# A change to a kernel

A Trainium2 kernel in Tile. Each change is traced through the code before it is run; then its result is given, and at the end why.

## The reference

~~~python
import jax, jax.numpy as jnp
from jax import lax
import numpy as np
D_MODEL = 1024
BATCH = 1
SEQ = 1024
DEPTH = 1
CHUNK = 64
HEAD_DIM = 64
RWKV_WIDTH = D_MODEL // 2
RWKV_HEADS = RWKV_WIDTH // HEAD_DIM
SC_WIDTH = D_MODEL // 4
SC_KERNEL = 3
CF_WIDTH = D_MODEL // 4
CF_KERNEL = 31
MIX_WIDTH = RWKV_WIDTH + SC_WIDTH + CF_WIDTH
IN_WIDTH = 3 * RWKV_WIDTH + 3 * SC_WIDTH + 2 * CF_WIDTH
DECAY_RANK = 64
ICLR_RANK = 64
GATE_RANK = 128
FFN_HIDDEN = ((8 * D_MODEL + 3 * 256 - 1) // (3 * 256)) * 256
NORM_EPS = 1e-6
LN_EPS = 1e-5
GN_EPS = 64e-5
kernel_name = "hymba_rwkv7_shortconv_conformer_trunk"
def rms_norm(x, g):
    x32 = x.astype(jnp.float32)
    y = x32 * lax.rsqrt(jnp.mean(x32 * x32, axis=-1, keepdims=True) + NORM_EPS)
    return (y * g.astype(jnp.float32)).astype(x.dtype)
def layer_norm(x, g, b):
    x32 = x.astype(jnp.float32)
    mu = jnp.mean(x32, axis=-1, keepdims=True)
    var = jnp.mean(jnp.square(x32 - mu), axis=-1, keepdims=True)
    y = (x32 - mu) * lax.rsqrt(var + LN_EPS)
    return (y * g.astype(jnp.float32) + b.astype(jnp.float32)).astype(x.dtype)
def token_shift(u):
    return jnp.pad(u[:, :-1], ((0, 0), (1, 0), (0, 0)))
def causal_dwconv(u, w):
    k_width, ch = w.shape
    return lax.conv_general_dilated(
        u, w[:, None, :].astype(u.dtype), window_strides=(1,), padding=[(k_width - 1, 0)],
        dimension_numbers=("NWC", "WIO", "NWC"), feature_group_count=ch)
def rwkv7_scan(r, w, k, v, a_vec, b_vec):
    xs = tuple(jnp.moveaxis(t, 1, 0) for t in (r, w, k, v, a_vec, b_vec))
    def step(S, inp):
        r_t, w_t, k_t, v_t, a_t, b_t = inp
        sa = jnp.einsum("bhij,bhj->bhi", S, a_t)
        S = S * w_t[:, :, None, :] + sa[..., None] * b_t[:, :, None, :] + v_t[..., None] * k_t[:, :, None, :]
        y = jnp.einsum("bhij,bhj->bhi", S, r_t)
        return S, y
    bsz, _, nh, nd = r.shape
    s0 = jnp.zeros((bsz, nh, nd, nd), jnp.float32)
    _, ys = lax.scan(step, s0, xs)
    return jnp.moveaxis(ys, 0, 1)
def rwkv7_group(h, rkv, mu_rkv, mu_wag, w0, w1, w2, a0, a1, a2, g1, g2, k_k, k_a, r_k, lnx_g, lnx_b):
    bsz, seq, _ = h.shape
    rkv = rkv + (token_shift(rkv) - rkv) * mu_rkv
    r, k, v = jnp.split(rkv, 3, axis=-1)
    dh = token_shift(h) - h
    xw = h + dh * mu_wag[0]
    xa = h + dh * mu_wag[1]
    xg = h + dh * mu_wag[2]
    w_log = -jax.nn.softplus(-(w0 + jnp.tanh(xw @ w1) @ w2).astype(jnp.float32)) - 0.5
    decay = jnp.exp(-jnp.exp(w_log))
    a = jax.nn.sigmoid((a0 + (xa @ a1) @ a2).astype(jnp.float32))
    g = jax.nn.sigmoid(xg @ g1) @ g2
    hs = lambda t: t.reshape(bsz, seq, RWKV_HEADS, HEAD_DIM)
    hp = lambda p: p.reshape(RWKV_HEADS, HEAD_DIM).astype(jnp.float32)
    r32, k32, v32 = (hs(t).astype(jnp.float32) for t in (r, k, v))
    a_h, w_h = hs(a), hs(decay)
    kk = k32 * hp(k_k)
    kk = kk / jnp.maximum(jnp.sqrt(jnp.sum(kk * kk, axis=-1, keepdims=True)), 1e-12)
    k32 = k32 * (1.0 + (a_h - 1.0) * hp(k_a))
    y = rwkv7_scan(r32, w_h, k32, v32, -kk, kk * a_h)
    mu = jnp.mean(y, axis=-1, keepdims=True)
    var = jnp.mean(jnp.square(y - mu), axis=-1, keepdims=True)
    y = (y - mu) * lax.rsqrt(var + GN_EPS)
    y = y * hp(lnx_g) + hp(lnx_b)
    bonus = jnp.sum(r32 * k32 * r_k.astype(jnp.float32), axis=-1, keepdims=True) * v32
    y = (y + bonus).reshape(bsz, seq, RWKV_WIDTH).astype(h.dtype)
    return y * g
def shortconv_group(sc_in, conv_w):
    gate_b, gate_c, u = jnp.split(sc_in, 3, axis=-1)
    return gate_b * causal_dwconv(gate_c * u, conv_w)
def conformer_group(cf_in, conv_w, conv_b, ln_g, ln_b):
    val, gate = jnp.split(cf_in, 2, axis=-1)
    u = val * jax.nn.sigmoid(gate)
    u = causal_dwconv(u, conv_w) + conv_b
    return jax.nn.silu(layer_norm(u, ln_g, ln_b))
def setup_inputs(seed: int = 0) -> dict:
    key = jax.random.key(seed)
    ks = iter(jax.random.split(key, 40))
    nrm = lambda shape, s: jax.random.normal(next(ks), shape, jnp.float32) * s
    unif = lambda shape: jax.random.uniform(next(ks), shape, jnp.float32)
    L = DEPTH
    return {
        "x": nrm((BATCH, SEQ, D_MODEL), 1.0),
        "w_in": nrm((L, D_MODEL, IN_WIDTH), D_MODEL ** -0.5),
        "mu_rkv": unif((L, 3 * RWKV_WIDTH)),
        "mu_wag": unif((L, 3, D_MODEL)),
        "w0": nrm((L, RWKV_WIDTH), 0.5),
        "w1": nrm((L, D_MODEL, DECAY_RANK), D_MODEL ** -0.5),
        "w2": nrm((L, DECAY_RANK, RWKV_WIDTH), 0.5 * DECAY_RANK ** -0.5),
        "a0": nrm((L, RWKV_WIDTH), 0.5),
        "a1": nrm((L, D_MODEL, ICLR_RANK), D_MODEL ** -0.5),
        "a2": nrm((L, ICLR_RANK, RWKV_WIDTH), 0.5 * ICLR_RANK ** -0.5),
        "g1": nrm((L, D_MODEL, GATE_RANK), D_MODEL ** -0.5),
        "g2": nrm((L, GATE_RANK, RWKV_WIDTH), GATE_RANK ** -0.5),
        "k_k": 0.85 + nrm((L, RWKV_WIDTH), 0.05),
        "k_a": 1.0 + nrm((L, RWKV_WIDTH), 0.05),
        "r_k": nrm((L, RWKV_HEADS, HEAD_DIM), 0.1),
        "lnx_g": 1.0 + nrm((L, RWKV_WIDTH), 0.05),
        "lnx_b": nrm((L, RWKV_WIDTH), 0.01),
        "sc_conv_w": nrm((L, SC_KERNEL, SC_WIDTH), SC_KERNEL ** -0.5),
        "cf_conv_w": nrm((L, CF_KERNEL, CF_WIDTH), CF_KERNEL ** -0.5),
        "cf_conv_b": nrm((L, CF_WIDTH), 0.01),
        "cf_ln_g": 1.0 + nrm((L, CF_WIDTH), 0.05),
        "cf_ln_b": nrm((L, CF_WIDTH), 0.01),
        "w_o": nrm((L, MIX_WIDTH, D_MODEL), MIX_WIDTH ** -0.5),
        "w_gate": nrm((L, D_MODEL, FFN_HIDDEN), D_MODEL ** -0.5),
        "w_up": nrm((L, D_MODEL, FFN_HIDDEN), D_MODEL ** -0.5),
        "w_down": nrm((L, FFN_HIDDEN, D_MODEL), FFN_HIDDEN ** -0.5),
        "pre_mix_g": 1.0 + nrm((L, D_MODEL), 0.05),
        "post_mix_g": 1.0 + nrm((L, D_MODEL), 0.05),
        "pre_ffn_g": 1.0 + nrm((L, D_MODEL), 0.05),
        "post_ffn_g": 1.0 + nrm((L, D_MODEL), 0.05),
    }
def reference(x, w_in, mu_rkv, mu_wag, w0, w1, w2, a0, a1, a2, g1, g2, k_k, k_a, r_k,
              lnx_g, lnx_b, sc_conv_w, cf_conv_w, cf_conv_b, cf_ln_g, cf_ln_b, w_o,
              w_gate, w_up, w_down, pre_mix_g, post_mix_g, pre_ffn_g, post_ffn_g):
    split_at = (3 * RWKV_WIDTH, 3 * RWKV_WIDTH + 3 * SC_WIDTH)
    for l in range(DEPTH):
        h = rms_norm(x, pre_mix_g[l])
        proj = h @ w_in[l]
        rkv, sc_in, cf_in = jnp.split(proj, split_at, axis=-1)
        y_rwkv = rwkv7_group(h, rkv, mu_rkv[l], mu_wag[l], w0[l], w1[l], w2[l], a0[l], a1[l], a2[l],
                             g1[l], g2[l], k_k[l], k_a[l], r_k[l], lnx_g[l], lnx_b[l])
        y_sc = shortconv_group(sc_in, sc_conv_w[l])
        y_cf = conformer_group(cf_in, cf_conv_w[l], cf_conv_b[l], cf_ln_g[l], cf_ln_b[l])
        mix = jnp.concatenate([y_rwkv, y_sc, y_cf], axis=-1) @ w_o[l]
        x = x + rms_norm(mix, post_mix_g[l])
        h2 = rms_norm(x, pre_ffn_g[l])
        f = (jax.nn.silu(h2 @ w_gate[l]) * (h2 @ w_up[l])) @ w_down[l]
        x = x + rms_norm(f, post_ffn_g[l])
    return x
_drawn_inputs = setup_inputs
def setup_inputs(seed=0):
    import zlib
    import numpy as np
    out = dict(_drawn_inputs(seed))
    spreads = {}
    factors = {'k_k': 64.0,
     'lnx_b': 21.553,
     'cf_conv_b': 7.924,
     'cf_ln_g': 2.705,
     'cf_ln_b': 22.234,
     'w1': 3.142,
     'w2': 3.128,
     'k_a': 3.255,
     'lnx_g': 4.107}
    for name, (base, spread) in spreads.items():
        noise = np.random.default_rng([zlib.crc32(name.encode()), seed]).standard_normal(out[name].shape)
        drawn = base * np.exp(spread * noise) if base else spread * noise
        out[name] = __import__('jax').numpy.asarray(drawn.astype(out[name].dtype))
    for name, factor in factors.items():
        out[name] = (out[name] * factor).astype(out[name].dtype)
    return out
~~~

## The kernel

This version passes the check below. Parts that the changes do not touch are left out, as marked.

~~~python
import math
from contextlib import ExitStack
import concourse.bass as bass
import concourse.tile as tile
from concourse import mybir
from concourse._compat import with_exitstack
F32 = mybir.dt.float32
F32R = mybir.dt.float32r
AF = mybir.ActivationFunctionType
ALU = mybir.AluOpType
AX = mybir.AxisListType
PSUM = bass.MemoryType.PSUM
DRAM = bass.MemoryType.DRAM
T = 1024
D = 1024
H = 512
NH = T // H
KT = D // 128
HID = 2816
NHID = HID // 128
KAP = math.exp(-0.5)
C_ID, C_TRI, C_BONES, C_CEN, C_LN = 0, 128, 256, 384, 512
C_MSTR, C_MINC, C_MOFF, C_I64, C_TT0, C_BIND, C_BM, C_MSEL = 640, 704, 768, 832, 896, 1152, 1154, 1156
C_N = 1158
FILL = 0.45
WB = 4
LOW = 0
V_MU, V_A0, V_KK, V_KA, V_RK, V_LG, V_LB = 0, 12, 16, 20, 24, 28, 32
V_SC, V_CFW, V_CFB, V_CFG, V_CFLB, V_PRE, V_PREF, V_WAG = 36, 42, 104, 106, 108, 110, 118, 126
V_N = 150
@with_exitstack
def tile_hymba_trunk(ctx, tc, x, w_in, vecs, w_l, w2a, a2, g2, w_o, w_gate, w_up, w_down,
                     gains, consts, out):
    nc = tc.nc
    te, ve, sc, gp, sy = nc.tensor, nc.vector, nc.scalar, nc.gpsimd, nc.sync
    cp = ctx.enter_context(tc.tile_pool(name="const", bufs=1))
    dr = ctx.enter_context(tc.tile_pool(name="scratch", bufs=1, space=DRAM))
    tp = ctx.enter_context(tc.tile_pool(name="acts", bufs=2))
    wp = ctx.enter_context(tc.tile_pool(name="weights", bufs=2))
    mp = ctx.enter_context(tc.tile_pool(name="work", bufs=1))
    sp = ctx.enter_context(tc.tile_pool(name="small", bufs=3))
    pA = ctx.enter_context(tc.tile_pool(name="pA", bufs=2, space=PSUM))
    pB = ctx.enter_context(tc.tile_pool(name="pB", bufs=4, space=PSUM))
    pS = ctx.enter_context(tc.tile_pool(name="pS", bufs=1, space=PSUM))
    cst = cp.tile([128, C_N], F32, name="cst")
    sy.dma_start(out=cst, in_=consts)
    vec = cp.tile([128, V_N], F32, name="vec")
    sy.dma_start(out=vec, in_=vecs)
    neg_half = cp.tile([128, 1], F32, name="neg_half")
    gp.memset(neg_half, -0.5)
    ident = cst[:, C_ID:C_ID + 128]
    def v1(col):
        return vec[:, col:col + 1]
    RING = {"e": 4, "ez": 4, "ld": 5, "am": 3, "AT": 1, "bv": 3, "sh": 2,  "RT": 3, "Vtok": 3, "Lo": 2, "Atok": 2,
            "Td": 1, "Nb": 1, "ZA": 4, "AKB": 2, "KB": 1, "Mg": 1, "yz": 1, "QM": 1, "Ac": 1, "Tc": 1, "tm": 1, "TT": 2}
    def wt(name, tag, shape, dtype=F32):
        return mp.tile(shape, dtype, name=name, tag=tag, bufs=RING[tag])
    ycat = dr.tile([D, T], F32, name="ycat")
    x1d = dr.tile([T, D], F32, name="x1d")
    mixd = [[[dr.tile([128, H], F32, name=f"mix{g}_{p}_{h}") for h in range(NH)] for p in range(4)] for g in range(5)]
    sgd = [dr.tile([H, 512], F32, name=f"sgd{h}") for h in range(NH)]
    def split(raw, hi, lo):
        sc.copy(hi, raw)
        ve.tensor_tensor(out=lo, in0=raw, in1=hi.bitcast(F32), op=ALU.subtract)
    def wsplit(raw, shape):
        hi = wp.tile(shape, F32R, name="whi", tag="whi", bufs=WB)
        lo = wp.tile(shape, F32R, name="wlo", tag="wlo", bufs=WB)
        split(raw, hi, lo)
        return hi, lo
    def weight(src):
        parts = []
        with tc.high_priority():
            for q in range(2):
                raw = wp.tile([128, 4, 128], F32, name="wraw", tag="wraw", bufs=3)
                sy.dma_start(out=raw, in_=src[:, 4 * q:4 * q + 4, :])
                parts.append(wsplit(raw, [128, 4, 128]))
        return parts
    def mm_unit(ps, w, act, stop=True):
        for k in range(KT):
            hi, lo = w[k // 4]
            mm3(ps, hi[:, k % 4, :], lo[:, k % 4, :], act[:, 0, k, :], act[:, 1, k, :], k == 0, stop and k == KT - 1)
            yield 0.65
    def mm3(ps, lhi, llo, rhi, rlo, start, stop):
        te.matmul(ps, lhsT=lhi, rhs=rhi, start=start, stop=False)
        te.matmul(ps, lhsT=lhi, rhs=rlo, start=False, stop=False)
        te.matmul(ps, lhsT=llo, rhs=rhi, start=False, stop=stop)
    def rsqrt_rows(pool, ssq, n, name):
        var = pool.tile([128, 1], F32, name=name + "v", tag="rsv")
        ve.tensor_scalar(out=var, in0=ssq, scalar1=1.0 / n, scalar2=1e-6, op0=ALU.mult, op1=ALU.add)
        rs = pool.tile([128, 1], F32, name=name + "r", tag="rsr")
        gp.tensor_tensor(out=rs, in0=var, in1=neg_half, op=ALU.pow)
        return rs
    def transpose_split(rows, gcol, hi, lo):
        for k in range(KT):
            pt = pB.tile([128, H], F32, name="pt", tag="b")
            for j in range(4):
                te.transpose(pt[:, j * 128:(j + 1) * 128], rows[j][:, k * 128:(k + 1) * 128], ident)
            sc.activation(hi[:, k, :], pt, AF.Copy, scale=v1(gcol + k))
            ve.scalar_tensor_tensor(out=lo[:, k, :], in0=pt, scalar=v1(gcol + k), in1=hi[:, k, :].bitcast(F32),
                                    op0=ALU.mult, op1=ALU.subtract)
    hT = []
    for h in range(NH):
        rows = []
        for j in range(4):
            t0 = h * H + j * 128
            xt = wt("xt", ("KB", "Mg", "QM")[(4 * h + j) % 3], [128, D])
            sy.dma_start(out=xt, in_=x[t0:t0 + 128, :])
            xs = wt("xs", "ZA" if h == 0 else ("AKB", "AKB", "yz", "QM")[j], [128, D])
            ssq = sp.tile([128, 1], F32, name="ssq", tag="ssq")
            sc.activation(xs, xt, AF.Square, accum_out=ssq)
# ... lines 111 to 113 left out
        hh = tp.tile([128, 2, KT, H], F32R, name="hT", tag="T")
        transpose_split(rows, V_PRE, hh[:, 0], hh[:, 1])
        hT.append(hh)
    def t2(name, tag="e", w=H):
        return wt(name, tag, [128, w])
    def yz(name, shape):
        return wt(name, "yz", shape)
    def pb(name):
        return pB.tile([128, H], F32, name=name, tag="b")
    omu = mp.tile([128, 12], F32, name="omu")
    ve.tensor_scalar(out=omu, in0=vec[:, V_MU:V_MU + 12], scalar1=-1.0, scalar2=1.0, op0=ALU.mult, op1=ALU.add)
    oka = mp.tile([128, 4], F32, name="oka")
    ve.tensor_scalar(out=oka, in0=vec[:, V_KA:V_KA + 4], scalar1=-1.0, scalar2=1.0, op0=ALU.mult, op1=ALU.add)
    def unit(w, h, name, box):
        ps = pA.tile([128, H], F32, name=name, tag="a")
        yield from mm_unit(ps, w, hT[h])
        box.append(ps)
    def shift_tile(name, prev, n, tag="sh"):
        t = t2(name, tag, H + n)
        if prev is None:
            gp.memset(t[:, 0:n], 0.0)
        else:
            gp.tensor_copy(out=t[:, 0:n], in_=prev[:, H:H + n])
        return t
    def row_rstd(sqs, rhs, nrhs, scale, eps, name, floor=False, tag="e"):
        pn = pS.tile([128, 4, nrhs], F32, name=name + "p", tag="s")
        for j in range(4):
            for q, sq in enumerate(sqs):
                te.matmul(pn[:, j, :], lhsT=sq[:, j * 128:(j + 1) * 128], rhs=rhs,
                          start=(q == 0), stop=(q == len(sqs) - 1))
        va = sp.tile([128, 4, nrhs], F32, name=name + "v", tag="va")
        if floor:
            ve.tensor_scalar(out=va, in0=pn, scalar1=eps, scalar2=None, op0=ALU.max)
        else:
            ve.tensor_scalar(out=va, in0=pn, scalar1=scale, scalar2=eps, op0=ALU.mult, op1=ALU.add)
        rs = sp.tile([128, 4, nrhs], F32, name=name + "r", tag="rs")
        gp.tensor_tensor(out=rs, in0=va, in1=neg_half.unsqueeze(2).to_broadcast([128, 4, nrhs]), op=ALU.pow)
        rx = t2(name + "x", tag)
        gp.tensor_copy(out=rx.rearrange("p (j q c) -> p j q c", j=4, q=nrhs),
                       in_=rs.unsqueeze(3).to_broadcast([128, 4, nrhs, 128 // nrhs]))
        return rx
    def bcast_rows(rx, name):
        pr = pb(name)
        for j in range(4):
            te.transpose(pr[:, j * 128:(j + 1) * 128], rx[:, j * 128:(j + 1) * 128], ident)
        return pr
    cfa = [[None, None], [None, None]]
    def cf_group(i):
        vals = []
        wv = weight(w_in[18 + i])
        for h in range(NH):
            box = []
            yield from unit(wv, h, "pv", box)
            t = t2("cfv", "am")
            sc.copy(t, box[0])
            vals.append(t)
        wg = weight(w_in[20 + i])
        u = None
        for h in range(NH):
# ... lines 173 to 177 left out
            u = mp.tile([128, H + 30], F32, name="cfu", tag=("ZA", "AKB")[i], bufs=RING[("ZA", "AKB")[i]])
# ... lines 179 to 184 left out
    def cf_taps(i, h, u):
        acc = t2("cfa", "ld")
        ve.tensor_scalar(out=acc, in0=u[:, 0:H], scalar1=v1(V_CFW + i * 31), scalar2=v1(V_CFB + i),
                         op0=ALU.mult, op1=ALU.add)
        for q in range(1, 31):
            ve.scalar_tensor_tensor(out=acc, in0=u[:, q:q + H], scalar=v1(V_CFW + i * 31 + q), in1=acc,
                                    op0=ALU.mult, op1=ALU.add)
            yield
        cfa[i][h] = acc
    taps = []
    def tap():
        while taps:
            if next(taps[0], 1) is None:
                return
            taps.pop(0)
    def cf_units():
        for i in range(2):
            yield from cf_group(i)
    def cf_norm(h):
        pm = pb("cfm")
        for i in range(2):
            te.matmul(pm, lhsT=cst[:, C_LN:C_LN + 128], rhs=cfa[i][h], start=(i == 0), stop=(i == 1))
        sqs = []
        for i in range(2):
# ... lines 209 to 212 left out
            sqs.append(sq)
        pr = bcast_rows(row_rstd(sqs, cst[:, C_LN:C_LN + 2], 2, 1.0, 1e-5, "cfr"), "cfb")
        for i in range(2):
            xc = cfa[i][h]
# ... lines 217 to 223 left out
    def lora():
        w2s = wt("w2s", "AT", [65, 512])
        sy.dma_start(out=w2s, in_=w2a)
        a2s = wt("a2s", "Td", [128, 512])
        sy.dma_start(out=a2s[64:128, :], in_=a2)
        g2s = wt("g2s", "Lo", [128, 512])
        sy.dma_start(out=g2s, in_=g2)
        for j in range(2):
            raw = wt("lraw", "yz", [128, KT, 128])
            sy.dma_start(out=raw, in_=w_l[j])
            wb = wt("lwb", "Mg", [128, KT, 128])
            wag = vec[:, V_WAG:V_WAG + 24].rearrange("p (m k) -> p m k", m=3)
            parts = [(0, 0, 64), (1, 64, 128)] if j == 0 else [(2, 0, 128)]
            for m, a, b in parts:
                gp.tensor_tensor(out=wb[:, :, a:b], in0=raw[:, :, a:b],
                                 in1=wag[:, m, :].unsqueeze(2).to_broadcast([128, KT, b - a]), op=ALU.mult)
            wa = raw
            gp.tensor_tensor(out=wa, in0=raw, in1=wb, op=ALU.subtract)
            sh = []
            for src in (wb, wa):
                ws = [wsplit(src[:, 4 * q:4 * q + 4, :], [128, 4, 128]) for q in range(2)]
                for h in range(NH):
                    box = []
                    yield from unit(ws, h, "pl", box)
                    if src is wb:
                        t = shift_tile("lsh", sh[0] if h else None, 1, "ez")
                        sc.copy(t[:, 1:H + 1], box[0])
                        sh.append(t)
                        continue
                    z = t2("lz", "am")
                    ve.tensor_tensor(out=z, in0=box[0], in1=sh[h][:, 0:H], op=ALU.add)
                    if j == 0:
                        zw = wt("zw", "am", [65, H])
                        gp.memset(zw[64:65, :], 1.0)
                        sc.activation(zw[0:64, :], z[0:64, :], AF.Tanh)
                        for q in range(4):
                            pw = pb("pw")
                            te.matmul(pw, lhsT=zw[:, q * 128:(q + 1) * 128], rhs=w2s, start=True, stop=True)
                            o = t2("sgo", "ez")
                            sc.activation(o, pw, AF.Sigmoid)
                            gp.dma_start(out=sgd[h][q * 128:(q + 1) * 128, :], in_=o)
                        for p in range(4):
                            pa_ = pb("pa_")
                            te.matmul(pa_, lhsT=a2s[64:128, p * 128:(p + 1) * 128], rhs=z[64:128, :],
                                      start=True, stop=True)
                            o = t2("ao", "ez")
                            sc.activation(o, pa_, AF.Sigmoid, bias=v1(V_A0 + p))
                            gp.dma_start(out=mixd[3][p][h], in_=o)
                    else:
                        sc.activation(z, z, AF.Sigmoid)
                        for p in range(4):
                            pg = pb("pg")
                            te.matmul(pg, lhsT=g2s[:, p * 128:(p + 1) * 128], rhs=z, start=True, stop=True)
                            o = t2("go", "ez")
                            sc.copy(o, pg)
                            gp.dma_start(out=mixd[4][p][h], in_=o)
    def rkv_units(p):
        for g in (1, 0, 2):
# ... lines 282 to 284 left out
            for h in range(NH):
# ... lines 286 to 288 left out
                prev = raw
                sc.copy(raw[:, 1:H + 1], box[0])
                t = t2("pm", "am")
                sc.activation(t, box[0], AF.Copy, scale=omu[:, col:col + 1])
                m = t2("m", "am")
                ve.scalar_tensor_tensor(out=m, in0=raw[:, 0:H], scalar=v1(V_MU + col), in1=t,
                                        op0=ALU.mult, op1=ALU.add)
                gp.dma_start(out=mixd[g][p][h], in_=m)
                yield 0.65
    def sc_units(i):
        cv = []
        w = weight(w_in[14 + i])
        for h in range(NH):
            box = []
            yield from unit(w, h, "psc", box)
            cc = t2("scc", "am")
            sc.copy(cc, box[0])
            cv.append(cc)
        w = weight(w_in[16 + i])
        u = None
        for h in range(NH):
# ... lines 310 to 316 left out
            for q in (1, 2):
                ve.scalar_tensor_tensor(out=acc, in0=u[:, q:q + H], scalar=v1(wc + q), in1=acc,
                                        op0=ALU.mult, op1=ALU.add)
        w = weight(w_in[12 + i])
        for h in range(NH):
# ... lines 322 to 325 left out
    state = {}
    hs = [slice(0, 64), slice(64, 128)]
    mstr = cst[:, C_MSTR:C_MSTR + 64].unsqueeze(1).unsqueeze(1).to_broadcast([128, 4, 2, 64])
    minc = cst[:, C_MINC:C_MINC + 64].unsqueeze(1).unsqueeze(1).to_broadcast([128, 4, 2, 64])
    def tt4(j):
        return slice(j * 128, (j + 1) * 128)
    def c64(t):
        return t.rearrange("p (c t) -> p c t", t=64)
    class Unit:
        def __init__(self, p, h):
            self.p, self.h = p, h
            self.pc = slice(p * 128, (p + 1) * 128)
        def ld(self, name, src, tag="ld"):
            t = t2(name, tag)
            sy.dma_start(out=t, in_=src)
            return t
        def s0(self):
            p, h = self.p, self.h
            self.sg = t2("sg", "ld")
            sy.dma_start(out=self.sg.rearrange("p (j c) -> p j c", j=4),
                         in_=sgd[h].rearrange("(j p) c -> p j c", p=128)[:, :, self.pc])
            self.k = self.ld("k", mixd[1][p][h])
            self.a = self.ld("a", mixd[3][p][h])
            self.r = self.ld("r", mixd[0][p][h])
            self.v = self.ld("v", mixd[2][p][h])
        def s1(self):
            p, h = self.p, self.h
            sg, k, a, r, v = self.sg, self.k, self.a, self.r, self.v
            RT = self.RT = t2("RT", "RT")
            pcu = pb("pcu")
            for j in range(4):
                te.matmul(pcu[:, tt4(j)], lhsT=sg[:, tt4(j)], rhs=cst[:, C_TRI:C_TRI + 128],
                          start=True, stop=True)
            sq = t2("sq")
            sc.activation(sq, k, AF.Square, scale=v1(V_KK + p))
            E = self.E = sp.tile([128, 8, 65], F32, name="E", tag="E", bufs=1)
            gp.memset(E[:, :, 0:1], 1.0)
            sc.activation(E[:, :, 1:65], pcu.rearrange("p (c t) -> p c t", t=64), AF.Exp, scale=-KAP)
            En = t2("En")
            sc.activation(En, pcu, AF.Exp, scale=KAP)
            yield 2.0
            rx = row_rstd([sq], cst[:, C_BIND:C_BIND + 2], 2, 1.0, 1e-24, "kn", floor=True)
            t1 = t2("t1")
            sc.activation(t1, a, AF.Identity, scale=v1(V_KA + p), bias=oka[:, p:p + 1])
            kp = t1
            gp.tensor_tensor(out=kp, in0=k, in1=t1, op=ALU.mult)
            ve.tensor_tensor(out=c64(RT), in0=c64(r), in1=E[:, :, 1:65], op=ALU.mult)
            yield 2.0
            KB = self.KB = wt("KB", "KB", [128, 2, H])
            ve.tensor_tensor(out=KB[:, 0, :], in0=kp, in1=En, op=ALU.mult)
            bn = t2("bn")
            ve.scalar_tensor_tensor(out=bn, in0=r, scalar=v1(V_RK + p), in1=kp, op0=ALU.mult, op1=ALU.mult)
            Pc = self.Pc = sp.tile([128, 8], F32, name="Pc", tag="Pc")
            gp.tensor_copy(out=Pc, in_=E[:, :, 64])
            yield 3.0
            prn = bcast_rows(rx, "prn")
            kk = t2("kk")
            ve.scalar_tensor_tensor(out=kk, in0=k, scalar=v1(V_KK + p), in1=prn, op0=ALU.mult, op1=ALU.mult)
            pbn = pb("pbn")
            te.matmul(pbn, lhsT=cst[:, C_BONES:C_BONES + 128], rhs=bn, start=True, stop=True)
            AT = self.AT = t2("AT", "AT")
            ve.scalar_tensor_tensor(out=c64(AT), in0=c64(kk), scalar=-1.0, in1=E[:, :, 0:64],
                                    op0=ALU.mult, op1=ALU.mult)
            gp.tensor_tensor(out=kk, in0=kk, in1=a, op=ALU.mult)
            ve.tensor_tensor(out=KB[:, 1, :], in0=kk, in1=En, op=ALU.mult)
            bv = self.bv = t2("bv", "bv")
            ve.tensor_tensor(out=bv, in0=pbn, in1=v, op=ALU.mult)
            Vtok = self.Vtok = wt("Vtok", "Vtok", [128, 4, 2, 64])
            pt = pb("ptv")
            for q in range(4):
                te.matmul(pt[:, tt4(q)], lhsT=v[:, tt4(q)], rhs=cst[:, C_CEN:C_CEN + 128], start=True, stop=True)
            sc.copy(Vtok.rearrange("p a b c -> p (a b c)"), pt)
            yield 1.0
        def s2(self):
            AT, KB, RT = self.AT, self.KB, self.RT
            AKB = self.AKB = wt("AKB", "AKB", [128, 2, 4, 2, 64])
            pss = [pb("pab"), pb("pab")]
            for c in range(8):
                for jh in range(2):
                    te.matmul(pss[jh][hs[c % 2], (c // 2) * 128:(c // 2 + 1) * 128],
                              lhsT=AT[hs[jh], c * 64:(c + 1) * 64],
                              rhs=KB[hs[jh], :, c * 64:(c + 1) * 64], start=True, stop=True)
            for jh in range(2):
                ve.tensor_tensor(out=AKB[:, jh], in0=pss[jh].rearrange("p (a b c) -> p a b c", a=4, b=2), in1=mstr,
                                 op=ALU.mult)
            yield 0
            Ac = wt("Ac", "Ac", [128, 8, 32])
            Ac2 = wt("Ac2", "Tc", [128, 8, 32])
            AB = AKB.rearrange("p j c q s -> p (j c) q s")[:, :, 1, :]
            ms = lambda b: cst[:, C_MSEL + b:C_MSEL + b + 1].unsqueeze(2).to_broadcast([128, 8, 32])
            gp.tensor_tensor(out=Ac, in0=AB[:, :, 0:32], in1=ms(0), op=ALU.mult)
            gp.tensor_tensor(out=Ac2, in0=AB[:, :, 32:64], in1=ms(1), op=ALU.mult)
            gp.tensor_tensor(out=Ac, in0=Ac, in1=Ac2, op=ALU.add)
            Mg = self.Mg = wt("Mg", "Mg", [128, 32, 32])
            ve.transpose(out=Mg.rearrange("p t s -> p s t"),
                         in_=Ac.rearrange("p n s -> p s n").unsqueeze(3).to_broadcast([128, 32, 8, 4]))
            gp.memset(Mg.rearrange("p t s -> p (t s)")[:, 0:1024:33], 1.0)
            TT = self.TT = wt("TT", "TT", [128, 8, 32])
            gp.tensor_copy(out=TT.rearrange("p a b -> p (a b)"), in_=cst[:, C_TT0:C_TT0 + 256])
            yield 0
            Lo = self.Lo = wt("Lo", "Lo", [128, 2, 4, 64])
            gp.tensor_tensor(out=Lo.rearrange("p j c s -> p (j c) s"), in0=AB,
                             in1=cst[:, C_MOFF:C_MOFF + 64].unsqueeze(1).to_broadcast([128, 8, 64]), op=ALU.mult)
            ZA = self.ZA = [wt("ZA", "ZA", [128, 4, 2, 128]) for _ in range(2)]
            pss = [pb("prb"), pb("prb")]
            for c in range(8):
                for z in range(2):
                    o = (c // 2) * 128 + z * 64
                    for jh in range(2):
                        te.matmul(pss[jh][hs[c % 2], o:o + 64], lhsT=KB[hs[jh], 1 - z, c * 64:(c + 1) * 64],
                                  rhs=RT[hs[jh], c * 64:(c + 1) * 64], start=True, stop=True)
            for jh in range(2):
                ve.tensor_tensor(out=ZA[jh][:, :, :, 0:64], in0=pss[jh].rearrange("p (a b c) -> p a b c", a=4, b=2),
                                 in1=minc, op=ALU.mult)
            yield 0
            Atok = self.Atok = wt("Atok", "Atok", [128, 4, 2, 64])
            pt = pb("pta")
            for q in range(4):
                te.transpose(pt[:, tt4(q)], AT[:, tt4(q)], ident)
            sc.copy(Atok.rearrange("p a b c -> p (a b c)"), pt)
            for z, src in ((0, 1), (1, 0)):
                pt = pb("ptz")
                for q in range(4):
                    te.transpose(pt[:, tt4(q)], KB[:, src, tt4(q)], ident)
                pv = pt.rearrange("p (a b c) -> p a b c", a=4, b=2)
                for jh in range(2):
                    sc.copy(ZA[jh][:, :, z, 64:128], pv[:, :, jh, :])
            yield 0
        def s3(self):
            Mg, TT = self.Mg, self.TT
            tm = wt("tm", "tm", [128, 8, 32])
            for t in range(1, 32):
                ni = t // 4 + 1
                ve.tensor_tensor(out=tm[:, 0:ni, 0:t + 1], in0=TT[:, 0:ni, 0:t + 1],
                                 in1=Mg[:, t, 0:t + 1].unsqueeze(1).to_broadcast([128, ni, t + 1]), op=ALU.mult)
                ve.tensor_reduce(out=TT[:, 0:ni, t:t + 1], in_=tm[:, 0:ni, 0:t + 1], axis=AX.X, op=ALU.add)
                if t % 2 == 0:
                    yield 1.0
            Tc = wt("Tc", "Tc", [128, 8, 32])
            ve.transpose(out=Tc.rearrange("p n (i q) -> p i n q", q=4), in_=TT.rearrange("p a b -> p (a b)"))
            Td = self.Td = wt("Td", "Td", [128, 2, 4, 64])
            gp.tensor_tensor(out=Td.rearrange("p j c (b s) -> p (j c) b s", b=2),
                             in0=Tc.unsqueeze(2).to_broadcast([128, 8, 2, 32]),
                             in1=cst[:, C_MSEL:C_MSEL + 2].unsqueeze(1).unsqueeze(3).to_broadcast([128, 8, 2, 32]),
                             op=ALU.mult)
            yield 3.0
        def apply(self, lhs, rhs, name):
            res = []
            for jh in range(2):
                ps = pb(name)
                for c in range(8):
                    te.matmul(ps[hs[c % 2], (c // 2) * 128:(c // 2 + 1) * 128],
                              lhsT=lhs(jh, c // 2, hs[c % 2]), rhs=rhs(jh, c // 2, hs[c % 2]),
                              start=True, stop=True)
                res.append(ps.rearrange("p (a b) -> p a b", a=4))
            return res
        def s4(self):
            Td, ZA, Lo, AKB, RT, Atok, Vtok = self.Td, self.ZA, self.Lo, self.AKB, self.RT, self.Atok, self.Vtok
            Y1 = yz("Y1", [128, 2, 4, 128])
            for jh, ps in enumerate(self.apply(lambda j, c, s: Td[s, j, c, :],
                                               lambda j, c, s: ZA[j][s, c, 0, :], "py1")):
                sc.copy(Y1[:, jh], ps)
            yield 1.3
            for jh, ps in enumerate(self.apply(lambda j, c, s: Lo[s, j, c, :],
                                               lambda j, c, s: Y1[s, j, c, :], "pz2")):
                ve.tensor_tensor(out=ZA[jh][:, :, 0, :], in0=ps, in1=ZA[jh][:, :, 0, :], op=ALU.add)
            yield 1.3
            Z = yz("Z", [128, 2, 4, 128])
            for jh, ps in enumerate(self.apply(lambda j, c, s: Td[s, j, c, :],
                                               lambda j, c, s: ZA[j][s, c, 0, :], "pz")):
                sc.copy(Z[:, jh], ps)
            yield 1.3
            for jh, ps in enumerate(self.apply(lambda j, c, s: AKB[s, j, c, 0, :],
                                               lambda j, c, s: Z[s, j, c, :], "ppk")):
                ve.tensor_tensor(out=ZA[jh][:, :, 1, :], in0=ps, in1=ZA[jh][:, :, 1, :], op=ALU.add)
            yield 0.6
            QM = self.QM = wt("QM", "QM", [128, 2, 4, 2, 64])
            i64 = cst[:, C_I64:C_I64 + 64].unsqueeze(1).to_broadcast([128, 4, 64])
            rt = RT.rearrange("p (a b c) -> p a b c", a=4, b=2)
            pss = [pb("pqm"), pb("pqm")]
            for q in range(4):
                for jh in range(2):
                    for c2 in range(2):
                        te.matmul(pss[c2][hs[jh], tt4(q)], lhsT=Atok[hs[c2], q, jh, :], rhs=Z[hs[c2], jh, q, :],
                                  start=True, stop=True)
            for c2 in range(2):
                pv = pss[c2].rearrange("p (a b c) -> p a b c", a=4, b=2)
                ve.tensor_tensor(out=QM[:, c2, :, 0, :], in0=pv[:, :, 0, :], in1=rt[:, :, c2, :], op=ALU.add)
                ve.tensor_tensor(out=QM[:, c2, :, 1, :], in0=pv[:, :, 1, :], in1=i64, op=ALU.add)
            yield 1.3
            yield 1.3
            Nb = self.Nb = wt("Nb", "Nb", [128, 4, 2, 64])
            Yb = self.Yb = t2("Yb", "ez")
            for c2 in range(2):
                ps = pb("pny")
                for q in range(4):
                    for jh in range(2):
                        te.matmul(ps[hs[jh], q * 64:(q + 1) * 64], lhsT=ZA[jh][hs[c2], q, 1, 64:128],
                                  rhs=Vtok[hs[c2], q, jh, :], start=True, stop=True)
                        te.matmul(ps[hs[jh], 256 + q * 64:256 + (q + 1) * 64], lhsT=Vtok[hs[c2], q, jh, :],
                                  rhs=ZA[jh][hs[c2], q, 1, 0:64], start=True, stop=True)
                sc.copy(Nb[:, :, c2, :], ps[:, 0:256].rearrange("p (a b) -> p a b", a=4))
                sc.copy(Yb.rearrange("p (a b c) -> p a b c", a=4, b=2)[:, :, c2, :],
                        ps[:, 256:512].rearrange("p (a b) -> p a b", a=4))
            yield 1.3
        def s6(self):
            p, h, QM, Pc, Nb = self.p, self.h, self.QM, self.Pc, self.Nb
            if h == 0:
                S = sp.tile([128, 64], F32, name="S", tag="S", bufs=2)
                gp.memset(S, 0.0)
            else:
                S = state[p]
            pya = pS.tile([128, H], F32, name="pya", tag="ya", bufs=1)
            for c in range(8):
                q = c // 2
                yc = slice(c * 64, (c + 1) * 64)
                ps = pS.tile([128, 64], F32, name="pst", tag="s", bufs=1)
                for jh in range(2):
                    te.matmul(ps[hs[jh], :], lhsT=cst[hs[jh], C_I64:C_I64 + 64], rhs=Nb[hs[jh], q, c % 2, :],
                              start=True, stop=False)
                for jh in range(2):
                    te.matmul(ps[hs[jh], :], lhsT=QM[hs[jh], c % 2, q, 1, :], rhs=S[hs[jh], :],
                              start=False, stop=True)
                Sn = sp.tile([128, 64], F32, name="S", tag="S", bufs=2)
                sc.activation(Sn, ps, AF.Copy, scale=Pc[:, c:c + 1])
                for jh in range(2):
                    te.matmul(pya[hs[jh], yc], lhsT=S[hs[jh], :], rhs=QM[hs[jh], c % 2, q, 0, :],
                              start=True, stop=True)
                S = Sn
                yield 0.65
            state[p] = S
            y = t2("y", "ez")
            ve.tensor_tensor(out=y, in0=pya, in1=self.Yb, op=ALU.add)
            g = self.ld("g", mixd[4][p][h], "ez")
            sq2 = t2("sq2", "ez")
            sc.activation(sq2, y, AF.Square)
            yield 1.3
            rx = row_rstd([sq2], cst[:, C_BIND:C_BIND + 2], 2, 1.0 / 64, 64e-5, "gn", tag="ez")
            yield 3.0
            prs = bcast_rows(rx, "prs")
            ve.tensor_tensor(out=y, in0=y, in1=prs, op=ALU.mult)
            ve.scalar_tensor_tensor(out=y, in0=y, scalar=v1(V_LG + p), in1=self.bv, op0=ALU.mult, op1=ALU.add)
            ve.scalar_tensor_tensor(out=y, in0=y, scalar=v1(V_LB + p), in1=g, op0=ALU.add, op1=ALU.mult)
            sy.dma_start(out=ycat[self.pc, h * H:(h + 1) * H], in_=y)
            yield 0
    def drain(g):
        for _ in g:
            pass
    done = [0]
    def filler_gen():
        for p in range(1, 4):
            yield from rkv_units(p)
            done[0] = p
        for i in range(2):
            yield from sc_units(i)
    def low(g):
        while True:
            with tc.high_priority(offset=-LOW):
                c = next(g, None)
            if c is None:
                return
            yield c
    filler = low(filler_gen())
    debt = [0.0]
    def fill(x):
        debt[0] += x * FILL
        while debt[0] > 0:
            c = next(filler, None)
            if c is None:
                debt[0] = 0.0
                return
            debt[0] -= c
    def need_rkv(p):
        while done[0] < p and next(filler, None) is not None:
            pass
    def weave(*gens):
        live = list(gens)
        while live:
            for g in list(live):
                c = next(g, None)
                if c is None:
                    live.remove(g)
                elif c:
                    fill(c)
    def drain_taps(g):
        for _ in g:
            tap()
# ... lines 613 to 622 left out
    def chain(*gens):
        for g in gens:
            yield from g
    drain(units[0].s2())
    for n, u in enumerate(units):
        gens = [u.s3()]
        if n:
# ... lines 630 to 638 left out
    gain = []
    for i, tag in ((0, "QM"), (1, "yz")):
        g = wt("gain", tag, [128, D])
        gp.dma_start(out=g, in_=gains[i:i + 1, :].to_broadcast([128, D]))
        gain.append(g)
    KORD = [4, 5, 6, 7, 0, 1, 2, 3]
    def load_y(h):
        yy = tp.tile([128, 2, KT, H], F32R, name="yT", tag="T")
        for k in KORD:
            raw = wp.tile([128, H], F32, name="wraw", tag="wraw", bufs=3)
            sy.dma_start(out=raw, in_=ycat[k * 128:(k + 1) * 128, h * H:(h + 1) * H])
            split(raw, yy[:, 0, k, :], yy[:, 1, k, :])
        return yy
    WO = ["ld"] * 5 + ["e"] * 4 + ["am"] * 3 + ["RT"] * 3 + ["bv"] * 3 + ["Vtok"] * 3 + ["Lo"] * 2 + ["AT"] + \
        ["Atok"] * 2 + ["ez"] * 4 + ["Td"] + ["sh"] * 2
    wo = {}
    def load_wo(dh):
        for k in KORD:
            raw = wp.tile([128, H], F32, name="wraw", tag="wraw", bufs=3)
            sy.dma_start(out=raw, in_=w_o[k * 128:(k + 1) * 128, dh * H:(dh + 1) * H])
            hi = wt("wohi", WO.pop(0), [128, H], F32R)
            lo = wt("wolo", WO.pop(0), [128, H], F32R)
            split(raw, hi, lo)
            wo[k, dh] = (hi, lo)
# ... lines 663 to 667 left out
    for h in range(NH):
        rows = []
        for j in range(4):
            t0 = h * H + j * 128
            pms = []
            x1 = wt("x1", "AKB", [128, D])
            ssq = sp.tile([128, 2], F32, name="ssm", tag="ssm")
            pp, tg = ((pA, "a"), (pB, "b"))[j % 2]
            for dh in range(2):
                pm = pp.tile([128, H], F32, name="pmx", tag=tg)
# ... lines 678 to 683 left out
            ss = sp.tile([128, 1], F32, name="ss1", tag="ss1")
            ve.tensor_tensor(out=ss, in0=ssq[:, 0:1], in1=ssq[:, 1:2], op=ALU.add)
            rs = rsqrt_rows(sp, ss, D, "mx")
            xt = wt("xt", ("KB", "Mg")[j % 2], [128, D])
            sy.dma_start(out=xt, in_=x[t0:t0 + 128, :])
            for dh in range(2):
                ds = slice(dh * H, (dh + 1) * H)
                ve.scalar_tensor_tensor(out=x1[:, ds], in0=pms[dh], scalar=rs, in1=gain[0][:, ds],
                                        op0=ALU.mult, op1=ALU.mult)
            gp.tensor_tensor(out=x1, in0=x1, in1=xt, op=ALU.add)
            sy.dma_start(out=x1d[t0:t0 + 128, :], in_=x1)
            xs = wt("xs", "ZA", [128, D])
            ss2 = sp.tile([128, 1], F32, name="ss2", tag="ss2")
            sc.activation(xs, x1, AF.Square, accum_out=ss2)
# ... lines 698 to 700 left out
        hh = tp.tile([128, 2, KT, H], F32R, name="h2T", tag="T")
        transpose_split(rows, V_PREF, hh[:, 0], hh[:, 1])
        hT2.append(hh)
    ACC = (["ld"] * 5 + ["e"] * 4 + ["ez"] * 4 + ["Lo"] * 2 + ["sh"])
# ... lines 705 to 708 left out
    FT = ["ZA"] * 4 + ["AKB"] * 2 + ["KB", "Mg"]
    XT = ["RT"] * 3 + ["Atok"] * 2 + ["Td", "AT"]
    DW = {"dhi": "bv", "dlo": "Vtok"}
    nf = 0
    for hb in range(NHID // 2):
        fs = []
        for j in range(2):
# ... lines 716 to 718 left out
            def gate(h):
                pg = pA.tile([128, H], F32, name="pg", tag="a")
                for _ in mm_unit(pg, wg, hT2[h]):
                    pass
                s = wt("s", "am", [128, H])
                sc.activation(s, pg, AF.Sigmoid)
                ve.tensor_tensor(out=s, in0=pg, in1=s, op=ALU.mult)
                ss.append(s)
            def up(h):
                s = ss[h]
                pu = pA.tile([128, H], F32, name="pu", tag="a")
                for _ in mm_unit(pu, wu, hT2[h]):
                    pass
                ve.tensor_tensor(out=s, in0=pu, in1=s, op=ALU.mult)
                f = wt("f", FT[len(fs) + 4 * (hb % 2)], [128, 2, H], F32R)
                split(s, f[:, 0, :], f[:, 1, :])
                fs.append(f)
# ... lines 736 to 743 left out
        for dh in range(2):
            for j in range(2):
                with tc.high_priority():
                    raw = wp.tile([128, H], F32, name="wraw", tag="wraw", bufs=3)
# ... lines 748 to 751 left out
                    else:
                        hi = wt("dhi", "bv", [128, H], F32R)
                        lo = wt("dlo", "Vtok", [128, H], F32R)
                        split(raw, hi, lo)
                        wd[j, dh] = (hi, lo)
        def down(i, dh):
            h, jj = i // 4, i % 4
            pd = pB.tile([128, H], F32, name="pd", tag="b")
            for j in range(2):
                f = fs[j * 2 + h]
                mm3(pd, f[:, 0, jj * 128:(jj + 1) * 128], f[:, 1, jj * 128:(jj + 1) * 128],
                    wd[j, dh][0], wd[j, dh][1], j == 0, j == 1)
            a = acc[i, dh]
            if hb == 0:
                sc.copy(a, pd)
            else:
                ve.tensor_tensor(out=a, in0=pd, in1=a, op=ALU.add)
        if not last:
            for dh in range(2):
                for i in range(8):
                    down(i, dh)
            continue
        for i in range(8):
            ssq = sp.tile([128, 2], F32, name="ssm", tag="ssm")
# ... lines 776 to 784 left out
            ss = sp.tile([128, 1], F32, name="ss1", tag="ss1")
            ve.tensor_tensor(out=ss, in0=ssq[:, 0:1], in1=ssq[:, 1:2], op=ALU.add)
            rs = rsqrt_rows(sp, ss, D, "fo")
            for dh in range(2):
                ds = slice(dh * H, (dh + 1) * H)
                a = acc[i, dh]
                ve.scalar_tensor_tensor(out=a, in0=a, scalar=rs, in1=gain[1][:, ds], op0=ALU.mult, op1=ALU.mult)
                (ve if i == 7 and dh else gp).tensor_tensor(out=a, in0=a, in1=xts[dh], op=ALU.add)
                sy.dma_start(out=out[i * 128:(i + 1) * 128, ds], in_=a)
def _constants(np):
# ... lines 795 to 805 left out
    c[:, C_MINC:C_MINC + 64] = q[:, None] <= s[None, :]
    c[:, C_MOFF:C_MOFF + 64] = (q[:, None] >= 32) & (s[None, :] < 32)
    c[:, C_I64:C_I64 + 64] = q[:, None] == s[None, :]
    i = np.arange(256)
# ... lines 810 to 813 left out
def kernel(**inputs):
# ... lines 815 to 820 left out
    def cols(a):
        a = np.asarray(a).reshape(-1, a.shape[-1] // 128, 128)
        return a.transpose(2, 0, 1).reshape(128, -1)
    def colblocks(w):
        n = w.shape[1] // 128
        return np.ascontiguousarray(w.reshape(KT, 128, n, 128).transpose(2, 1, 0, 3))
# ... lines 827 to 840 left out
    ]
    nc = _bacc.Bacc("TRN2", target_bir_lowering=False, num_devices=1)
    arrays, args = {}, []
    for name, a in feeds:
        a = np.ascontiguousarray(a)
        arrays[f"in_{name}"] = a
        args.append(nc.dram_tensor(f"in_{name}", a.shape, _mybir.dt.from_np(a.dtype), kind="ExternalInput").ap())
    args.append(nc.dram_tensor("out_0", (T, D), F32, kind="ExternalOutput").ap())
# ... lines 849 to 853 left out
~~~

## The check

Each version is built for the chip and then run in the instruction-level simulator with its race detector on. The run must end, and the outputs must be finite and agree with the reference within bounds. A version can fail by a data race, a semaphore race, a deadlock, NaN or inf, wrong values, a read of memory that it has not written, or a refusal by the build. The simulator fills memory that was never written with NaN and refuses most reads of bytes that still belong to an earlier tile. Tile gives a tile its slot at its first write; tiles of one tag take their slots in the order in which the code first writes them, while other ready work may be reordered; a deadlock over slots is found when the kernel is built.

## Change 1, to the kernel above

~~~diff
--- before.py
+++ after.py
@@ -423,9 +423,16 @@
             TT = self.TT = wt("TT", "TT", [128, 8, 32])
             gp.tensor_copy(out=TT.rearrange("p a b -> p (a b)"), in_=cst[:, C_TT0:C_TT0 + 256])
             yield 0
-            Lo = self.Lo = wt("Lo", "Lo", [128, 2, 4, 64])
-            gp.tensor_tensor(out=Lo.rearrange("p j c s -> p (j c) s"), in0=AB,
-                             in1=cst[:, C_MOFF:C_MOFF + 64].unsqueeze(1).to_broadcast([128, 8, 64]), op=ALU.mult)
+            LT = self.LT = wt("LT", "Lo", [128, 2, 4, 64])
+            gp.memset(LT[:, :, :, 0:32], 0.0)
+            pss = [pb("plt"), pb("plt")]
+            for c in range(8):
+                for jh in range(2):
+                    te.matmul(pss[jh][hs[c % 2], (c // 2) * 32:(c // 2 + 1) * 32],
+                              lhsT=KB[hs[jh], 1, c * 64:(c + 1) * 64],
+                              rhs=AT[hs[jh], c * 64 + 32:(c + 1) * 64], start=True, stop=True)
+            for jh in range(2):
+                sc.copy(LT[:, jh, :, 32:64], pss[jh][:, 0:128].rearrange("p (a b) -> p a b", a=4))
             ZA = self.ZA = [wt("ZA", "ZA", [128, 4, 2, 128]) for _ in range(2)]
             pss = [pb("prb"), pb("prb")]
             for c in range(8):
@@ -480,19 +487,25 @@
                 res.append(ps.rearrange("p (a b) -> p a b", a=4))
             return res
         def s4(self):
-            Td, ZA, Lo, AKB, RT, Atok, Vtok = self.Td, self.ZA, self.Lo, self.AKB, self.RT, self.Atok, self.Vtok
-            Y1 = yz("Y1", [128, 2, 4, 128])
-            for jh, ps in enumerate(self.apply(lambda j, c, s: Td[s, j, c, :],
-                                               lambda j, c, s: ZA[j][s, c, 0, :], "py1")):
-                sc.copy(Y1[:, jh], ps)
+            Td, ZA, LT, AKB, RT, Atok, Vtok = self.Td, self.ZA, self.LT, self.AKB, self.RT, self.Atok, self.Vtok
+            pss = [pb("plu"), pb("plu")]
+            for jh in range(2):
+                for c in range(8):
+                    te.matmul(pss[jh][hs[c % 2], (c // 2) * 32:(c // 2 + 1) * 32], lhsT=LT[hs[c % 2], jh, c // 2, :],
+                              rhs=Td[hs[c % 2], jh, c // 2, 0:32], start=True, stop=True)
+            for jh in range(2):
+                gp.memset(LT[:, jh, :, 32:64], 0.0)
+                sc.copy(LT[:, jh, :, 0:32], pss[jh][:, 0:128].rearrange("p (a b) -> p a b", a=4))
+            yield 0.6
+            Z = yz("Z", [128, 2, 4, 128])
+            res = self.apply(lambda j, c, s: Td[s, j, c, :], lambda j, c, s: ZA[j][s, c, 0, :], "pz")
+            for jh, ps in enumerate(res):
+                sc.copy(Z[:, jh], ps)
             yield 1.3
-            for jh, ps in enumerate(self.apply(lambda j, c, s: Lo[s, j, c, :],
-                                               lambda j, c, s: Y1[s, j, c, :], "pz2")):
-                ve.tensor_tensor(out=ZA[jh][:, :, 0, :], in0=ps, in1=ZA[jh][:, :, 0, :], op=ALU.add)
-            yield 1.3
-            Z = yz("Z", [128, 2, 4, 128])
-            for jh, ps in enumerate(self.apply(lambda j, c, s: Td[s, j, c, :],
-                                               lambda j, c, s: ZA[j][s, c, 0, :], "pz")):
+            for jh, ps in enumerate(res):
+                for c in range(8):
+                    te.matmul(ps[hs[c % 2], c // 2, :], lhsT=LT[hs[c % 2], jh, c // 2, :],
+                              rhs=Z[hs[c % 2], jh, c // 2, :], start=False, stop=True, skip_group_check=True)
                 sc.copy(Z[:, jh], ps)
             yield 1.3
             for jh, ps in enumerate(self.apply(lambda j, c, s: AKB[s, j, c, 0, :],
~~~

### Trace

1. The diff, hunk by hunk.
   - s2 replaces `Lo` (a masked `AB`) with `LT`, tag "Lo", shape [128, 2, 4, 64]. It adds a GpSimd memset of columns 0:32, 16 matmuls into two "b" banks ("plt") and two ScalarE copies into columns 32:64.
   - s4 drops `Y1` and the add into `ZA[jh][:, :, 0, :]`. It adds 16 "plu" matmuls (LT by Td), a rewrite of both halves of LT, and a yield.
   - s4 then computes "pz" from the unmodified `ZA`, copies it to `Z` (tag "yz"), yields, adds 16 matmuls with `start=False` into the same two banks, and copies again into `Z`.

2. Space and shapes. LT has 2·4·64 = 512 fp32 columns, as `Lo` had, so the tag "Lo" does not grow. "plt" and "plu" use columns 0 to 127 of a 512-column bank. Each output is at `(c // 2) * 32`; c=0 gives 0:32, c=4 gives 64:96 and c=7 gives 96:128 on partitions 64-127. The view `pss[jh][:, 0:128]` as (a b) with a=4 is [128, 4, 32], which matches `LT[:, jh, :, 32:64]`. Every byte read there has been written.

3. Does LT hold the right block in s2? `lhsT=KB[hs[jh], 1, 64 tokens]` has K=64 channels and M=64 tokens s; `rhs=AT[..., c*64+32:(c+1)*64]` has N=32 tokens t. The result is A[t, s] for t in 32..63, transposed. The old "pab" matmul gave A[t, s] with t on partitions from the same operands exchanged. No strict mask is applied, so entries with s of 32 or more are extra. They are answered by `Td`: its product with `cst[:, C_MSEL:C_MSEL + 2]` is a block select by partition, and its columns 0:32 appear to keep only the first 32 rows of each chunk. The constant's fill is left out, but the old use of Td as a block-diagonal inverse agrees with this. The extra entries then meet zeros.

4. Does "plu" keep the algebra? out[m, n] = sum over k of LT[k, m]·Td[k, n]. Columns m below 32 of LT are zero by the memset, so rows 0-31 of U are zero; rows 32-63 hold L·Td. U goes to `LT[:, jh, :, 0:32]`, and 32:64 becomes zero. LT as lhsT then gives U^T·Z = Td^T·L^T·Z. The old code formed Td^T(ZA + L^T·Td^T·ZA), which is Z0 + Td^T·L^T·Z0. The new plan is thus equal, provided that the last matmul adds onto Z0.

5. Ordering of the LT rewrite. For jh=0 the GpSimd memset and the ScalarE copy follow the matmuls that read LT. The copy depends on PSUM from those reads, and the memset is a write after a read that Tile tracks by tile access. The two writes touch disjoint columns. GpSimd touches SBUF only, and ScalarE moves the PSUM data, which is legal.

6. Can the held banks deadlock? `res` keeps two of the four "b" slots across a yield. The other woven code asks for at most two together ("pab", "prb") or one ("prn", "pbn"), and the fillers printed use `pA`. Release needs only LT and Z, both produced without another "b" slot after "pz". No cycle over slots appears. `Z` is one tile written twice, with the reads of its first value coming before each second write of the same jh half; Tile orders those too.

7. Are the new matmuls' written bits set as the add needs? `apply` issues, for each jh, eight matmuls into one bank: `te.matmul(ps[hs[c % 2], (c // 2) * 128:(c // 2 + 1) * 128], ..., start=True, stop=True)`. The Trainium skill's PSUM page states that a first matmul of a group clears the bits, not the data, of the whole 2 KiB bank on the quadrants it writes, then sets them on its own columns.
   - c=0: partitions 0-63, columns 0:128 set.
   - c=1: the same columns on partitions 64-127; other quadrants, so c=0 is untouched.
   - c=2: partitions 0-63 again, the whole bank's bits cleared there, columns 128:256 set. The bits of c=0 are gone, its data stays.
   - c=3: clears c=1's bits on partitions 64-127 likewise.
   - c=4 clears c=2's, c=5 clears c=3's.
   - c=6 and c=7: only columns 384:512 remain set, on each half.
   
   The first `sc.copy(Z[:, jh], ps)` still reads correct data, as only bits were cleared, and a ScalarE read changes no bit.

8. The second pass, by hand. `te.matmul(ps[hs[c % 2], c // 2, :], ..., start=False, stop=True, skip_group_check=True)`:
   - c=0: columns 0:128 on partitions 0-63, bits clear, so the element is overwritten with U^T·Z; Z0 is lost.
   - c=1 through c=5: the same overwrite, in columns 0:384.
   - c=6 and c=7: bits set, so the product is added as intended.
   
   `skip_group_check=True` names a check; nothing in it sets a bit. No matmul between the passes writes these banks, because the tiles are still live.

9. Size of the error. For chunks 0 to 5, columns 32:64 of LT are zero, so rows 32-63 of Z become exactly zero. Rows 0-31 hold only the correction term. That is six of eight chunks in every unit. The second `sc.copy(Z[:, jh], ps)` carries this to "ppk" and "pqm", hence to `QM`, the state and `y`. All of it is finite.

10. Other uses of start flags near it. In s6 the two `start=True` matmuls lie on partitions 0-63 and 64-127, different quadrants, so their `start=False` successors still find set bits. In "plt" and "plu" nothing accumulates, and cleared bits leave data readable. Those places close.

11. Weighing. Shapes, slots, ordering and algebra hold. The accumulation in step 8 fails on every schedule, since the order of matmuls on TensorE fixes the bits. The forecast is finite but wrong outputs, with three quarters of the chunks losing their first term.

Verdict before the run: it gives wrong values (chance of passing: 5 in 100).

### Result

The version gave wrong values.

~~~text
output 0 (1, 1024, 1024): relative error 9.636e-02 (under 2e-2 is asked for); farthest at (0, 691, 18): 0.7868156433105469 for 2.339024543762207
~~~

## Trying a fix

Steps 7 and 8 found it: the `start=True` matmuls of "pz" leave chunks 0 to 5 with cleared bits, so `start=False` overwrites Z0. This gives finite values and the relative error 9.636e-02 against 2e-2 at output 0, farthest (0, 691, 18). The repair must add explicitly.

~~~diff
--- before.py
+++ after.py
@@ -503,9 +503,7 @@
                 sc.copy(Z[:, jh], ps)
             yield 1.3
-            for jh, ps in enumerate(res):
-                for c in range(8):
-                    te.matmul(ps[hs[c % 2], c // 2, :], lhsT=LT[hs[c % 2], jh, c // 2, :],
-                              rhs=Z[hs[c % 2], jh, c // 2, :], start=False, stop=True, skip_group_check=True)
-                sc.copy(Z[:, jh], ps)
+            for jh, ps in enumerate(self.apply(lambda j, c, s: LT[s, j, c, :],
+                                               lambda j, c, s: Z[s, j, c, :], "pzu")):
+                ve.tensor_tensor(out=Z[:, jh], in0=ps, in1=Z[:, jh], op=ALU.add)
             yield 1.3
             for jh, ps in enumerate(self.apply(lambda j, c, s: AKB[s, j, c, 0, :],
~~~

The correction now lands in its own two "b" banks, where nothing accumulates, and VectorE adds it to the Z0 held in `Z`, so no written bit matters. The add has one PSUM input and works in place on equal [128, 4, 128] views, as the old `ZA` add did. The "pz" banks are free after the first copy. The remaining risk is a slip in `LT` or `Td` that the lost term hid; the algebra of step 4 speaks against it. Chance of passing: 91 in 100.

The patched version passed the check.

The run confirms that the factored correction through `LT`, added to Z0 in SBUF, gives values within bounds; the patched version was not run on a chip. The patch cures the fault: "pzu" accumulates onto nothing. It gives up the accumulation in the "pz" banks for two more "b" tiles and a VectorE add per half. An explicit add is not the only repair, although the try says that it must be one: a start flag on the first "pz" matmul alone, in each bank and partition half, would also leave the bits of all columns set for the second pass. In the other printed `start=False` calls no further start falls in the same bank and quadrants between a group's start and its last matmul, so none needs mending.

## Why change 1 failed

The rule comes from the Trainium skill's PSUM page: a matmul with the start flag clears the written bits, not the data, of the whole 2 KiB bank on the quadrants it writes, and one without the flag adds only where the bit is set.

Before the change, the same `start=True` calls in `apply` were safe because nothing accumulated onto those banks afterwards. By the same page a chip would also lose the terms, with no error raised.

The trace in hindsight. The forecast was right, by the real cause. Steps 7 and 8 decided it, by following the bits in issue order and drawing the overwrite from them. Step 3 rested partly on the fill of the `C_MSEL` constant, which is left out; the patched version keeps that block select and the `LT` algebra and passes. It also keeps the LT rewrite of step 5. The slot question of step 6 was settled by the failing version, which was built and ran to its end with `res` held across the yield.

To carry over. When a change adds `start=False` matmuls onto a bank filled earlier by several `start=True` matmuls, replay the written bits per bank and quadrant in issue order, since each start also clears the written bits of its neighbours' columns, on the quadrants it writes.
